# A change to a kernel

A Trainium2 kernel in Tile. Each change is traced through the code before it is run; then its result is given, and at the end why.

## The inputs

From the reference program:

~~~python
D_MODEL = 1024
BATCH = 1
SEQ = 512
DEPTH = 1
CHUNK = 64
D_CONV = 1024
CONV_WIDTH = 3
HEAD_DIM = 64
N_HEADS = 16
D_ATT = N_HEADS * HEAD_DIM
Q_BLOCK = 128
N_GROUPS = 4
EXPERTS_PER_GROUP = 8
N_EXPERTS = N_GROUPS * EXPERTS_PER_GROUP
TOP_K = 2
D_EXPERT = 512
MOE_BLOCK = 256
EPS = 1e-6
SPLITS = (D_CONV, D_CONV, D_CONV, D_ATT, D_ATT, D_ATT, N_HEADS, D_MODEL, D_MODEL)
D_IN_PROJ = sum(SPLITS)
kernel_name = "hybrid_conv_fox_hiermoe_block"
_drawn_inputs = setup_inputs
def setup_inputs(seed: int = 0) -> dict:
    key = jax.random.key(seed)
    ks = jax.random.split(key, 20)
    f32 = jnp.float32
    nrm = lambda k, shape, fan: jax.random.normal(k, shape, f32) * (fan ** -0.5)
    return {
        "x": jax.random.normal(ks[0], (BATCH, SEQ, D_MODEL), f32),
        "norm_mix_g": 1.0 + 0.02 * jax.random.normal(ks[1], (D_MODEL,), f32),
        "w_in": nrm(ks[2], (D_MODEL, D_IN_PROJ), D_MODEL),
        "conv_w": nrm(ks[3], (CONV_WIDTH, D_CONV), CONV_WIDTH),
        "conv_b": 0.01 * jax.random.normal(ks[4], (D_CONV,), f32),
        "b_forget": jax.random.uniform(ks[5], (N_HEADS,), f32, 1.0, 6.0),
        "w_conv_out": nrm(ks[6], (D_CONV, D_MODEL), D_CONV),
        "w_att_out": nrm(ks[7], (D_ATT, D_MODEL), D_ATT),
        "w_out": nrm(ks[8], (D_MODEL, D_MODEL), D_MODEL),
        "norm_ffn_g": 1.0 + 0.02 * jax.random.normal(ks[9], (D_MODEL,), f32),
        "w_router_group": nrm(ks[10], (D_MODEL, N_GROUPS), D_MODEL),
        "w_router_expert": nrm(ks[11], (N_GROUPS, D_MODEL, EXPERTS_PER_GROUP), D_MODEL),
        "w_e_gate": nrm(ks[12], (N_EXPERTS, D_MODEL, D_EXPERT), D_MODEL),
        "w_e_up": nrm(ks[13], (N_EXPERTS, D_MODEL, D_EXPERT), D_MODEL),
        "w_e_down": nrm(ks[14], (N_EXPERTS, D_EXPERT, D_MODEL), D_EXPERT),
        "norm_final_g": 1.0 + 0.02 * jax.random.normal(ks[15], (D_MODEL,), f32),
    }
def setup_inputs(seed=0):
    import zlib
    import numpy as np
    out = dict(_drawn_inputs(seed))
    spreads = {}
    factors = {'conv_b': 4.929, 'norm_final_g': 2.864}
    for name, (base, spread) in spreads.items():
        noise = np.random.default_rng([zlib.crc32(name.encode()), seed]).standard_normal(out[name].shape)
        drawn = base * np.exp(spread * noise) if base else spread * noise
        out[name] = __import__('jax').numpy.asarray(drawn.astype(out[name].dtype))
    for name, factor in factors.items():
        out[name] = (out[name] * factor).astype(out[name].dtype)
    return out
~~~

## The kernel

This version passes the check below. Parts that the changes do not touch are left out, as marked.

~~~python
import math
from contextlib import ExitStack
from itertools import islice
import numpy as np
import concourse.bass as bass
import concourse.bacc as _bacc
import concourse.tile as _tile
from concourse import bass_utils, mybir
from concourse.masks import make_identity
from concourse._compat import with_exitstack
F32 = mybir.dt.float32
F32R = mybir.dt.float32r
BF = mybir.dt.bfloat16
I32 = mybir.dt.int32
U32 = mybir.dt.uint32
AF = mybir.ActivationFunctionType
ALU = mybir.AluOpType
AX = mybir.AxisListType
PSUM = bass.MemoryType.PSUM
DRAM = bass.MemoryType.DRAM
P = 128
T = 512
D = 1024
NK = D // P
NTB = T // P
NH = 16
DH = 64
EPS = 1e-6
CW = 256
NEG = -1e30
BIG = 1 << 16
NB_B = 6
NHALF, XHALF = 5, 1
GRP = 3
# ... lines 35 to 40 left out
def block_kernel(ctx, tc, x, norm_mix_g, w_in, conv_w, conv_b, b_forget, w_conv_out,
# ... lines 42 to 46 left out
    const = ctx.enter_context(tc.tile_pool(name="const", bufs=1))
    dram = ctx.enter_context(tc.tile_pool(name="dram", bufs=1, space=DRAM))
    identf = const.tile([P, P], F32, name="identf")
# ... lines 50 to 62 left out
    psp = ph1.enter_context(tc.tile_pool(name="psp", bufs=2, space=PSUM))
# ... lines 64 to 66 left out
    HK = NK // 2
# ... lines 68 to 70 left out
    def load_w(src, name):
# ... lines 72 to 75 left out
        for i in range(2):
            hl = [t.rearrange("p (k f) -> p k f", k=HK) for t in half(f"{name}_{i}")]
            split(raw[:, i * HK:(i + 1) * HK, :n], hl[0][:, :, :n], hl[1][:, :, :n])
            for r, t in zip(res, hl):
                r.append(t)
        return res
    def blk(t, k, sl):
        return t[k // HK][:, k % HK, sl] if isinstance(t, list) else t[:, k, sl]
    def mm3(ps, lhs, rhs, lsl, rsl):
        i = 0
        for k in range(NK):
            for a, b in ((0, 0), (0, 1), (1, 0)):
                nc.tensor.matmul(ps, blk(lhs[a], k, lsl), blk(rhs[b], k, rsl),
                                 start=i == 0, stop=i == 3 * NK - 1)
                i += 1
    hT = (hpool.tile([P, NK, T], F32R, name="hT_hi"), hpool.tile([P, NK, T], F32R, name="hT_lo"))
    def rsqrt(dst, ss, pool):
        n = ss.shape[-1]
        v = pool.tile([P, n], F32, tag="rs_v", name="rs_v")
        nc.vector.tensor_scalar(v, ss, 1.0 / D, EPS, op0=ALU.mult, op1=ALU.add)
# ... lines 96 to 98 left out
        nc.vector.tensor_single_scalar(y.bitcast(I32), v.bitcast(I32), 1, op=ALU.logical_shift_right)
        nc.vector.tensor_scalar(y.bitcast(I32), y.bitcast(I32), -1.0, float(0x5F3759DF),
                                op0=ALU.mult, op1=ALU.add)
        t = pool.tile([P, n], F32, tag="rs_t", name="rs_t")
        for i in range(3):
            nc.vector.scalar_tensor_tensor(t, y, y, vh, op0=ALU.mult, op1=ALU.mult)
            nc.vector.scalar_tensor_tensor(dst if i == 2 else y, t, 1.5, y, op0=ALU.add, op1=ALU.mult)
    NV = 4 * NK
    cols = const.tile([P, NV], F32, name="cols")
    pre = {}
    with tc.tile_pool(name="s0", bufs=2, side="right") as s0:
        gmix = s0.tile([P, D], F32, name="gmix", bufs=1)
        nc.scalar.dma_start(gmix, norm_mix_g.rearrange("(o d) -> o d", o=1).to_broadcast([P, D]))
        vrow = s0.tile([NV, P], F32, name="vrow", bufs=1)
        for i in range(3):
            nc.gpsimd.dma_start(vrow[i * NK:(i + 1) * NK], conv_w[i].rearrange("(k p) -> k p", p=P))
        nc.gpsimd.dma_start(vrow[3 * NK:4 * NK], conv_b.rearrange("(k p) -> k p", p=P))
        xs = []
        for tb in range(NTB):
            xt = s0.tile([P, D], F32, name=f"xt{tb}", bufs=1)
            nc.sync.dma_start(xt, x[tb * P:(tb + 1) * P])
            xs.append(xt)
            if tb == 1:
                pre["v"] = load_w(w_in[:, COL_V:COL_V + CW], "v0")
        for tb in range(NTB):
            ss = s0.tile([P, 1], F32, tag="ss", name="ss")
            sq = s0.tile([P, D], F32, tag="sq", name="sq")
            nc.scalar.activation(sq, xs[tb], AF.Square, accum_out=ss)
            rstd = s0.tile([P, 1], F32, tag="rstd", name="rstd")
            rsqrt(rstd, ss, s0)
            xn = s0.tile([P, D], F32, tag="xn", name="xn")
            nc.vector.scalar_tensor_tensor(xn, xs[tb], rstd, gmix, op0=ALU.mult, op1=ALU.mult)
            for k4 in range(2):
                pt = psp.tile([P, 4, P], F32, tag="proj", name="pt")
                for k in range(4):
                    kk = 4 * k4 + k
                    nc.tensor.transpose(pt[:, k], xn[:, kk * P:(kk + 1) * P], identf)
                ks, ts_ = slice(4 * k4, 4 * k4 + 4), slice(tb * P, (tb + 1) * P)
                nc.scalar.activation(hT[0][:, ks, ts_], pt, AF.Copy)
                nc.vector.tensor_sub(hT[1][:, ks, ts_], pt, hT[0][:, ks, ts_].bitcast(F32))
        pv = psp.tile([P, T], F32, tag="proj", name="pv")
        nc.tensor.transpose(pv[:, :NV], vrow, identf[:NV, :NV])
        nc.vector.tensor_copy(cols, pv[:, :NV])
    ncd = dram.tile([NH, T], F32, name="ncd")
    with tc.tile_pool(name="fp", bufs=1) as fp:
# ... lines 144 to 153 left out
        nc.scalar.activation(e, az, AF.Exp, scale=-1.0)
# ... lines 155 to 162 left out
        nc.vector.tensor_scalar(acc, s2, 2.0 / 15, 2.0 / 13, op0=ALU.mult, op1=ALU.add)
# ... lines 164 to 176 left out
    opool = ph1.enter_context(tc.tile_pool(name="opool", bufs=1))
    NSG = 2
    sgp = opool.tile([P, NSG, T], F32, name="sgp")
    def gate_units():
        for fb in range(NSG):
            if fb % 2 == 0:
                w = load_w(w_in[:, COL_GA + fb * P:COL_GA + fb * P + CW], f"ga{fb}")
# ... lines 184 to 187 left out
    oT = (opool.tile([P, NK, T], F32R, tag="ohi", name="oT_hi"),
          opool.tile([P, NK, T], F32R, tag="olo", name="oT_lo"))
    PT_OFF = (0, 512, 896, 1152)
    PT_Q0 = (0, 128, 256, 256)
    P_OFF = (0, 128, 384, 768)
    with tc.tile_pool(name="att", bufs=2, side="right") as att, \
            tc.tile_pool(name="ps_s", bufs=2, space=PSUM) as ps_s, \
            tc.tile_pool(name="ps_t", bufs=2, space=PSUM) as ps_t, \
            tc.tile_pool(name="ps_o", bufs=2, space=PSUM) as ps_o:
# ... lines 197 to 199 left out
        for i in range(2):
            pr = (att.tile([P, 1408], F32R, name=f"PThi{i}", bufs=1),
                  att.tile([P, 1408], F32R, name=f"PTlo{i}", bufs=1))
            for a in range(2):
                nc.scalar.activation(pr[a][:, 1152:1280], zt, AF.Copy)
            PTs.append(pr)
        qk = {}
        vv = {}
        def proj_v(g):
            w = pre["v"] if g == 0 else load_w(w_in[:, COL_V + g * CW:COL_V + (g + 1) * CW], f"v{g}")
# ... lines 210 to 212 left out
            for t2 in range(2):
                ps = psp.tile([P, 2, CW], F32, tag="proj", name=f"psv{g}_{t2}")
                for j in range(2):
                    tb = 2 * t2 + j
                    mm3(ps[:, j], hT, w, slice(tb * P, (tb + 1) * P), slice(0, CW))
                for j in range(2):
                    hi, lo = (t[:, 2 * t2:2 * t2 + 2] for t in vv[2 * g + j])
                    pj = ps[:, :, j * P:(j + 1) * P]
                    nc.scalar.activation(hi, pj, AF.Copy)
                    nc.vector.tensor_sub(lo, pj, hi.bitcast(F32))
                yield
        def proj_qk(g):
            for nm, c0 in (("q", COL_Q), ("k", COL_K)):
                w = load_w(w_in[:, c0 + g * CW:c0 + (g + 1) * CW], f"{nm}{g}")
                for j in range(2):
# ... lines 228 to 233 left out
                    nc.scalar.activation(hi, ps, AF.Copy, scale=sc)
                    nc.vector.scalar_tensor_tensor(lo, ps, sc, hi.bitcast(F32),
                                                   op0=ALU.mult, op1=ALU.subtract)
# ... lines 237 to 242 left out
        def scores(h):
# ... lines 244 to 248 left out
            Pt = att.tile([P, 1280], F32, tag="P", name=f"P{h}")
            mx = att.tile([P, NTB], F32, tag="mx", name=f"mx{h}")
            sm = att.tile([P, NTB], F32, tag="sm", name=f"sm{h}")
            for qb in range(NTB):
# ... lines 253 to 259 left out
                nc.vector.tensor_tensor_reduce(Pt[:, P_OFF[qb]:P_OFF[qb] + kw], ps[:, :kw], nct[:, :kw],
                                               1.0, NEG, ALU.add, ALU.max, mx[:, qb:qb + 1])
            nc.vector.tensor_scalar_mul(mx, mx, -1.0)
            for qb in range(NTB):
                kw = (qb + 1) * P
                sl = slice(P_OFF[qb], P_OFF[qb] + kw)
                nc.scalar.activation(Pt[:, sl], Pt[:, sl], AF.Exp, bias=mx[:, qb:qb + 1],
                                     accum_out=sm[:, qb:qb + 1])
            nc.vector.reciprocal(sm, sm)
            for qb in range(NTB):
                kw = (qb + 1) * P
                sl = slice(P_OFF[qb], P_OFF[qb] + kw)
                nc.vector.tensor_scalar_mul(Pt[:, sl], Pt[:, sl], sm[:, qb:qb + 1])
            st[h] = Pt
        def transp(h):
            Pt = st.pop(h)
            PT = PTs[h % 2]
            for kb in range(NTB):
                ps = ps_t.tile([P, T], F32, tag="t", name=f"t{h}_{kb}")
                n = (NTB - kb) * P
                for qb in range(kb, NTB):
                    nc.tensor.transpose(ps[:, (qb - kb) * P:(qb - kb + 1) * P],
                                        Pt[:, P_OFF[qb] + kb * P:P_OFF[qb] + (kb + 1) * P], identf)
                o = PT_OFF[kb] + (P if kb == 3 else 0)
                nc.scalar.activation(PT[0][:, o:o + n], ps[:, :n], AF.Copy)
                nc.vector.tensor_sub(PT[1][:, o:o + n], ps[:, :n], PT[0][:, o:o + n].bitcast(F32))
        def pvmm(h):
# ... lines 287 to 298 left out
            nc.scalar.activation(oT[0][rows, pair], po[rows], AF.Copy)
# ... lines 300 to 323 left out
                pvmm(h)
    x2p = ctx.enter_context(tc.tile_pool(name="x2p", bufs=1, side="right"))
    rt = ctx.enter_context(tc.tile_pool(name="rt", bufs=1, side="right"))
    h2d = dram.tile([T, D], F32, name="h2d")
    gffn = rt.tile([P, D], F32, name="gffn")
    nc.sync.dma_start(gffn, norm_ffn_g.rearrange("(o d) -> o d", o=1).to_broadcast([P, D]))
# ... lines 330 to 356 stand in the diff
    gf = rt.tile([P, 16], F32, name="gf")
    gidx = rt.tile([P, 16], I32, name="gidx")
    with tc.tile_pool(name="mga", bufs=1, side="right") as mga:
# ... lines 360 to 368 stand in the diff
            nc.vector.tensor_single_scalar(vs[:, 0], vi, 8, op=ALU.logical_shift_right)
            nc.vector.tensor_single_scalar(vs[:, 1], vi, 255, op=ALU.bitwise_and)
            for i in range(2):
                nc.vector.tensor_copy(vhl[:, :, i], vs[:, i].unsqueeze(2).to_broadcast([P, NTB, 16]))
            nc.vector.tensor_scalar_add(vhl[:, :, 0], vhl[:, :, 0], -float(BIG // 256))
            m = x2p.tile([P, NK, T], F32, tag="x2", name="m")
            def gated(w_src, src, col, last):
                for c in range(D // CW):
                    if last or 2 * c >= NSG:
                        wg = load_w(w_in[:, col + c * CW:col + (c + 1) * CW], f"g{col}_{c}")
                    wy = load_w(w_src[:, c * CW:(c + 1) * CW], f"y{col}_{c}")
                    for j in range(2):
                        fb = 2 * c + j
                        sl = slice(j * P, (j + 1) * P)
                        if last or fb >= NSG:
                            pg = ps_m.tile([P, T], F32, tag="m", name=f"pg{col}_{fb}")
                            mm3(pg, wg, hT, sl, slice(0, T))
                            sg = mg.tile([P, T], F32, tag="sg", name=f"sg{col}_{fb}")
                            nc.scalar.activation(sg, pg, AF.Sigmoid)
                        else:
                            sg = sgp[:, fb]
                        py = ps_m.tile([P, T], F32, tag="m", name=f"py{col}_{fb}")
                        mm3(py, wy, src, sl, slice(0, T))
                        if not last:
                            nc.vector.tensor_mul(m[:, fb], py, sg)
                        else:
                            nc.vector.tensor_mul(sg, py, sg)
                            nc.vector.tensor_add(m[:, fb], m[:, fb], sg)
                            split(m[:, fb], mT[0][:, fb], mT[1][:, fb])
            gated(w_att_out, oT, COL_GA, False)
            tT = (opool.tile([P, NK, T], F32R, tag="ohi", name="tT_hi"),
                  opool.tile([P, NK, T], F32R, tag="olo", name="tT_lo"))
            for c in range(D // CW):
                pcs = {}
                for nm, col in (("c", COL_C), ("u", COL_U), ("b", COL_B)):
                    w = load_w(w_in[:, col + c * CW:col + (c + 1) * CW], f"{nm}{c}")
                    for j in range(2):
# ... lines 406 to 408 left out
                        if nm == "c":
                            cs = mg.tile([P, T], F32, tag="cs", name=f"cs{fb}")
                            nc.scalar.activation(cs, ps, AF.Copy)
                            pcs[j] = cs
                        elif nm == "u":
                            zz = mg.tile([P, T + 2], F32, tag="zz", name=f"zz{fb}")
                            nc.vector.memset(zz[:, 0:2], 0.0)
                            nc.vector.tensor_mul(zz[:, 2:], ps, pcs[j])
                            acc = mg.tile([P, T], F32, tag="acc", name=f"acc{fb}")
                            cw = [cols[:, i * NK + fb:i * NK + fb + 1] for i in range(3)]
                            cb = cols[:, 3 * NK + fb:3 * NK + fb + 1]
                            nc.scalar.activation(acc, zz[:, 0:T], AF.Identity, bias=cb, scale=cw[0])
                            for i in (1, 2):
                                nc.vector.scalar_tensor_tensor(acc, zz[:, i:i + T], cw[i], acc,
                                                               op0=ALU.mult, op1=ALU.add)
# ... lines 424 to 426 left out
                            nc.vector.tensor_mul(acc, ps, acc)
                            split(acc, tT[0][:, fb], tT[1][:, fb])
            gated(w_conv_out, tT, COL_GC, True)
# ... lines 430 to 435 stand in the diff
            pool = ring[nchunk[0] % len(ring)]
            nchunk[0] += 1
            raw = pool.tile([P, NK * CW], F32, tag="wraw", name=f"raw_{name}")
# ... lines 439 to 442 left out
        def expert_loads():
# ... lines 444 to 446 left out
            for n in range(33):
                if n < 32:
                    yield gate(ORDER[n], 1)
                if n > 0:
                    for i in range(2):
                        yield chunk(w_e_down[ORDER[n - 1], i * CW:(i + 1) * CW], f"d{ORDER[n - 1]}_{i}")
# ... lines 453 to 459 left out
        def prefetch(n):
            for _ in range(n):
                ready.append(next(loads))
        x2 = x2p.tile([P, NTB, D], F32, tag="x2", name="x2")
        with tc.tile_pool(name="xo", bufs=2, side="right") as xo_, \
                tc.tile_pool(name="ps_a", bufs=3, space=PSUM) as ps_a, \
# ... lines 466 to 473 stand in the diff
                mm3(ps, mT, w, slice(tb * P, (tb + 1) * P), slice(0, CW))
                nc.vector.tensor_add(x2[:, tb, cs], ps, x2[:, tb, cs])
                sq = xo_.tile([P, CW], F32, tag="sq", name="sq2")
                nc.scalar.activation(sq, x2[:, tb, cs], AF.Square, accum_out=sst[:, tb, c:c + 1])
            def x2_transp(c, tb):
# ... lines 479 to 511 stand in the diff
                nc.vector.tensor_tensor(pen, iotf[:, 0:4].unsqueeze(1).to_broadcast([P, n, 4]),
                                        gif.to_broadcast([P, n, 4]), op=ALU.not_equal)
# ... lines 514 to 522 stand in the diff
                    nc.vector.max_index(ei8[:, i], me8[:, i], li)
                eif = small([n, 2], "eif")
                nc.vector.tensor_copy(eif, ei8[:, :, 0:2])
                M12 = M12s[:, tt]
                nc.vector.tensor_tensor(M12.rearrange("p n c e -> p (n c) e"),
                                        iotf[:, 0:32].unsqueeze(1).to_broadcast([P, 2 * n, 32]),
                                        eif.rearrange("p n c -> p (n c)").unsqueeze(2).to_broadcast([P, 2 * n, 32]),
                                        op=ALU.is_equal)
                nc.vector.tensor_add(Mb[:, tt], M12[:, :, 0], M12[:, :, 1])
                pr = ps_b.tile([P, n, 32], F32, tag="b", name=f"pr{t0}")
                for i in range(n):
                    for t in range(t0 + i):
                        nc.tensor.matmul(pr[:, i], onesb, Mb[:, t], start=t == 0, stop=False)
                    nc.tensor.matmul(pr[:, i], trib, Mb[:, t0 + i], start=t0 + i == 0, stop=True)
                hb = small([n, 2], "hb")
                nc.vector.tensor_scalar(hb, eif, 16.0, None, op0=ALU.is_ge)
                e16 = e16s[:, tt]
                nc.vector.scalar_tensor_tensor(e16, hb, -16.0, eif, op0=ALU.mult, op1=ALU.add)
                B = small([n, 2, 32], "B", BF)
                for i in range(n):
                    for c in range(2):
                        nc.vector.scalar_tensor_tensor(
                            B[:, i, c].rearrange("p (a b) -> p a b", a=2),
                            iotf[:, 0:16].unsqueeze(1).to_broadcast([P, 2, 16]), e16s[:, t0 + i, c:c + 1],
                            vhl[:, t0 + i], op0=ALU.is_equal, op1=ALU.mult)
                rk = rks[:, tt]
                for i in range(n):
                    for c in range(2):
# ... lines 551 to 568 stand in the diff
                x2_block(o[0], tb, o[1])
            for tb in range(NTB):
                nc.sync.dma_start(x2[:, tb], x[tb * P:(tb + 1) * P])
            for c in range(2):
                o = load_o(c)
                for tb in range(NTB):
                    block(o, tb)
                    if c > 0 or tb > 0:
                        x2_transp(c if tb > 0 else c - 1, (tb - 1) % NTB)
# ... lines 578 to 594 stand in the diff
                    norm_rows(0)
                    norm_rows(1)
                if tb == 3:
                    route(2, 1)
                    norm_rows(2)
# ... lines 600 to 605 stand in the diff
    mo = ctx.enter_context(tc.tile_pool(name="mo", bufs=2, side="right"))
    ps_x = ctx.enter_context(tc.tile_pool(name="ps_x", bufs=2, space=PSUM))
# ... lines 608 to 618 stand in the diff
            out=xgs[p % 2], out_offset=None, in_=h2d,
            in_offset=bass.IndirectOffsetOnAxis(ap=gidx[:, p:p + 1], axis=0),
            bounds_check=T - 1, oob_is_err=False)
    def make_xT(p):
        XT = mo.tile([P, NK, 2, P], F32R, tag="XT", name=f"XT{p}")
        for k4 in range(2):
            pt = ps_x.tile([P, 4, 2, DH], F32, tag="x", name=f"pxt{p}_{k4}")
            for k in range(4):
                kk = 4 * k4 + k
                nc.tensor.transpose(pt[:, k], xgs[p % 2][:, kk * P:(kk + 1) * P], identf)
            s = slice(4 * k4, 4 * k4 + 4)
            nc.scalar.activation(XT[:, s, :, 0:DH], pt, AF.Copy)
            nc.vector.tensor_sub(XT[:, s, :, DH:P], pt, XT[:, s, :, 0:DH].bitcast(F32))
# ... lines 632 to 658 stand in the diff
        gval, den = tiny("gval"), tiny("den")
        nc.vector.reciprocal(gval, sg)
        nc.vector.tensor_scalar_add(den, ee, 1.0)
# ... lines 662 to 668 stand in the diff
        src = wts
        for i in range(3):
            nc.vector.tensor_copy(wb, src)
            nc.vector.tensor_copy(w3[:, i], wb)
# ... lines 673 to 675 left out
        pw = ps_y.tile([P, 48], F32, tag="y", name="pw")
        for tb in range(NTB):
            for c in range(2):
                B3 = mo.tile([P, 3, 16], BF, tag="B3", name="B3")
                nc.vector.scalar_tensor_tensor(B3, iotf[:, 0:16].unsqueeze(1).to_broadcast([P, 3, 16]),
                                               e16s[:, tb, c:c + 1],
                                               w3[:, :, c, tb].unsqueeze(2).to_broadcast([P, 3, 16]),
                                               op0=ALU.is_equal, op1=ALU.mult)
                nc.tensor.matmul(pw, A12[:, tb, c], B3.rearrange("p a b -> p (a b)"),
                                 start=tb == 0 and c == 0, stop=tb == NTB - 1 and c == 1)
        ws_ = mo.tile([P, 16], F32, name="ws_", bufs=1)
        nc.vector.tensor_copy(ws_, pw[:, 0:16])
        for i in (1, 2):
# ... lines 689 to 694 stand in the diff
        nhalf[0] += 1
        hl = [t.rearrange("p (k f) -> p k f", k=2) for t in half(f"{name}_{i}", pool)]
        split(raw[:, 2 * i:2 * i + 2], hl[0], hl[1])
        return hl
    def up_mm(ps, hl, i, XT, j):
        for k in range(2):
            for n in range(2):
                nc.tensor.matmul(ps, XT[:, 2 * i + k, j], hl[n][:, k],
                                 start=i == 0 and k == 0 and n == 0, stop=i == 3 and k == 1 and n == 1)
    def fold(ps, name):
        t = mo.tile([DH, T], F32, tag="t" + name, name="t" + name, bufs=1)
        nc.scalar.activation(t, ps[DH:P], AF.Copy)
        nc.vector.tensor_add(t, t, ps[0:DH])
        return t
    def transpose_h(h):
        hTt = mo.tile([P, 4, DH], F32, tag="hTe", name="hTe")
        pt = ps_x.tile([P, 4, DH], F32, tag="x", name="pht")
        for f in range(4):
            nc.tensor.transpose(pt[:, f], h[:, f * P:(f + 1) * P], identf[:DH, :DH])
        nc.scalar.activation(hTt, pt, AF.Copy)
        return hTt
    def down_mm(hTt, raws, n):
        py = ps_y.tile([DH, T], F32, tag="y", name="py")
# ... lines 718 to 721 left out
    def weigh(Y, e, py, n):
        ns = slice(n * T, (n + 1) * T)
        wcol = wsl[:, e:e + 1]
        nc.scalar.activation(Y[0:DH, ns], py, AF.Copy, scale=wcol)
        nc.vector.scalar_tensor_tensor(Y[DH:P, ns], py, wcol, Y[0:DH, ns].bitcast(F32),
                                       op0=ALU.mult, op1=ALU.subtract)
    def slot_map(e):
        S = mo.tile([P, T], F32R, tag="S", name=f"S{e}", bufs=GRP + 2)
        nc.vector.tensor_scalar(S, iot512, gfd[:, e:e + 1], None, op0=ALU.is_equal)
        return S
    def combine_unit(group, u):
        tb, ns = u // 2, slice(u % 2 * T, (u % 2 + 1) * T)
        ps = ps_k.tile([P, T], F32, tag="k", name="pk")
        for i, (S, Y) in enumerate(group):
            nc.tensor.matmul(ps, S[:, tb * P:(tb + 1) * P], Y[:, ns],
                             start=i == 0, stop=i == len(group) - 1)
        nc.vector.tensor_add(x2[:, tb, ns], ps, x2[:, tb, ns])
    def final(tb):
        ss = mo.tile([P, 1], F32, tag="ss", name="ss")
        o = mo.tile([P, D], F32, tag="XT", name="fo")
        nc.scalar.activation(o, x2[:, tb], AF.Square, accum_out=ss)
        rsqrt(rs2[:, tb:tb + 1], ss, mo)
# ... lines 744 to 750 stand in the diff
    eidd = dram.tile([16, 1], I32, name="eidd")
    def ov_tables():
        def tiny(name, shape, dt=F32):
            return mo.tile(shape, dt, name=name, bufs=1)
        oinit = tiny("oinit", [P, 8], I32)
        nc.vector.memset(oinit, BIG)
        nc.gpsimd.dma_start(ovs.rearrange("(p s) o -> p (s o)", p=P), oinit)
        xt = tiny("xt", [P, 32])
        nc.vector.tensor_scalar(xt, cnt, float(DH), None, op0=ALU.is_gt)
        for i in range(2, 8):
            nc.vector.scalar_tensor_tensor(xt, cnt, float(DH * i), xt, op0=ALU.is_gt, op1=ALU.add)
        zr = tiny("zr", [P, 32])
        nc.vector.memset(zr, 0.0)
        incl = tiny("incl", [P, 32])
        nc.vector.tensor_tensor_scan(incl, xt, zr, 0.0, op0=ALU.add, op1=ALU.add)
        ioto = tiny("ioto", [16, 1], I32)
        nc.gpsimd.iota(ioto, pattern=[[0, 1]], base=0, channel_multiplier=1)
        iotof = tiny("iotof", [16, 1])
        nc.vector.tensor_copy(iotof, ioto)
        eid = tiny("eid", [16, 1])
        le = tiny("le", [16, 32])
        nc.vector.tensor_scalar(le, incl[:16], iotof, 0.0, op0=ALU.is_le, op1=ALU.add, accum_out=eid)
        eidi = tiny("eidi", [16, 1], I32)
        nc.vector.tensor_scalar_min(eidi, eid, 31.0)
        nc.gpsimd.dma_start(eidd, eidi)
        novi = tiny("novi", [1, 1], I32)
        nc.vector.tensor_copy(novi, incl[0:1, 31:32])
        st = tiny("st", [P, 32])
        nc.vector.tensor_sub(st, incl, xt)
        sa = tiny("sa", [P, NTB, 2])
        jk = tiny("jk", [P, 32])
        for tb in range(NTB):
            for c in range(2):
                nc.vector.scalar_tensor_tensor(jk, st, float(DH), M12s[:, tb, c], op0=ALU.mult, op1=ALU.mult,
                                               accum_out=sa[:, tb, c:c + 1])
        lo = tiny("lo", [P, NTB, 2])
        nc.vector.tensor_scalar(lo, rks, float(DH), float(BIG), op0=ALU.is_lt, op1=ALU.mult)
        nc.vector.scalar_tensor_tensor(sa, rks, -float(DH), sa, op0=ALU.add, op1=ALU.add)
        sai = tiny("sai", [P, NTB, 2], I32)
        nc.vector.tensor_add(sai, sa, lo)
        vals = tiny("vals", [P, NTB, 2], I32)
        nc.gpsimd.iota(vals, pattern=[[P, NTB], [T, 2]], base=0, channel_multiplier=1)
        for tb in range(NTB):
            for c in range(2):
                nc.gpsimd.indirect_dma_start(
                    out=ovs, out_offset=bass.IndirectOffsetOnAxis(ap=sai[:, tb, c:c + 1], axis=0),
                    in_=vals[:, tb, c:c + 1], in_offset=None, bounds_check=1023, oob_is_err=False)
        return novi
    def ov_loop(novi):
        nov = nc.values_load(novi[0:1, 0:1], min_val=0, max_val=15,
                             skip_runtime_bounds_check_because="at most 1023 // 64 tiles")
        nc.gpsimd.dma_start(wtd.rearrange("(c b p) o -> p (c b o)", c=2, p=P), wts)
        with tc.For_i(0, nov, 1) as o:
            def tiny(name, dt=F32):
                return mo.tile([DH, 1], dt, name="o_" + name, bufs=1)
            si = tiny("si", I32)
            nc.gpsimd.dma_start(si, ovs[bass.ds(o * DH, DH)])
            ei = mo.tile([1, 1], I32, name="o_ei", bufs=1)
            nc.sync.dma_start(ei, eidd[bass.ds(o, 1)])
            er = nc.sync.value_load(ei[0:1, 0:1], min_val=0, max_val=31)
            sff, gff, gii, wo = tiny("sff"), tiny("gff"), tiny("gii", I32), tiny("wo")
            nc.vector.tensor_copy(sff, si)
            nc.vector.tensor_scalar(gff, sff, float(T), -float(T), op0=ALU.is_ge, op1=ALU.mult)
# ... lines 814 to 820 stand in the diff
                bounds_check=T - 1, oob_is_err=False)
            nc.gpsimd.indirect_dma_start(
                out=wo, out_offset=None, in_=wtd, in_offset=bass.IndirectOffsetOnAxis(ap=si[:, 0:1], axis=0),
                bounds_check=2 * T - 1, oob_is_err=False)
            So = mo.tile([DH, T], F32, tag="S", name="o_S", bufs=GRP + 2)
            nc.vector.tensor_scalar(So, iot512[:DH], gff, None, op0=ALU.is_equal)
            xT = mo.tile([P, NK, DH], F32, tag="S", name="o_xT", bufs=GRP + 2)
            for k4 in range(2):
                pt = ps_x.tile([P, 4, DH], F32, tag="x", name="pto")
                for k in range(4):
                    nc.tensor.transpose(pt[:, k], xo[:, (4 * k4 + k) * P:(4 * k4 + k + 1) * P], identf[:DH, :DH])
                nc.vector.tensor_copy(xT[:, 4 * k4:4 * k4 + 4], pt)
            def wload(src, i):
                raw = mo.tile([P, NK * CW], F32, tag="XT", name="raw_o")
# ... lines 835 to 839 left out
            for src in (w_e_gate, w_e_up):
# ... lines 841 to 843 left out
                    for k in range(4):
                        nc.tensor.matmul(ps[:DH], xT[:, 4 * i + k], w[:, k],
                                         start=i == 0 and k == 0, stop=i == 1 and k == 3)
                t = mo.tile([DH, T], F32, tag="ta" if src is w_e_gate else "tu", name="to", bufs=1)
# ... lines 848 to 854 stand in the diff
                py = down_mm(hTo, wd, n)
                nc.scalar.activation(yo[:, n * T:(n + 1) * T], py, AF.Copy, scale=wo)
            for tb in range(NTB):
                for n in range(2):
                    ns = slice(n * T, (n + 1) * T)
                    ps = ps_k.tile([P, T], F32, tag="k", name="pko")
                    nc.tensor.matmul(ps, So[:, tb * P:(tb + 1) * P], yo[:, ns], start=True, stop=True)
# ... lines 862 to 877 stand in the diff
        ov_loop(ov_tables())
    with tc.manual_schedule():
        raw = take()
# ... lines 881 to 885 left out
        for n, e in enumerate(ORDER):
            j, p = n % 2, n // 2
            XT = XTs[p]
# ... lines 889 to 891 left out
                for _ in range(min(k, quota)):
                    combine_unit(full, units.pop(0))
                    quota -= 1
# ... lines 895 to 900 stand in the diff
                hTt = transpose_h(prev[1])
            gs.append(split_half(raw, 1, f"g{e}b"))
            some_units(1)
            raws = [take(), take()] if prev is not None else None
            raw = take()
# ... lines 906 to 912 stand in the diff
            raw = take()
            us += [split_half(raw, i, f"u{e}b") for i in range(2)]
            if prev is not None:
                weigh(Y, ep, py, 0)
# ... lines 917 to 919 left out
            if prev is not None:
                py = down_mm(hTt, raws, 1)
                S = slot_map(ep)
                weigh(Y, ep, py, 1)
# ... lines 924 to 932 left out
            for i in range(4):
                up_mm(pu, us[i], i, XT, j)
# ... lines 935 to 939 left out
            if prev is not None:
                group.append((S, Y))
# ... lines 942 to 945 left out
            prev = (e, u)
        hTt = transpose_h(prev[1])
        gfin = load_gfin()
# ... lines 949 to 955 stand in the diff
        group.append((S, Y))
        for u in range(2 * NTB):
            combine_unit(group, u)
            if u % 2:
                final(u // 2)
_INS = ["x", "norm_mix_g", "w_in", "conv_w", "conv_b", "b_forget", "w_conv_out", "w_att_out", "w_out",
        "norm_ffn_g", "w_router_group", "w_router_expert", "w_e_gate", "w_e_up", "w_e_down",
        "norm_final_g"]
_OUTS = [((1, 512, 1024), "float32")]
def kernel(**inputs):
# ... lines 966 to 972 left out
    for name in _INS:
        a = _np.ascontiguousarray(inputs[name])
        arrays[f"in_{name}_dram"] = a
        args.append(nc.dram_tensor(f"in_{name}_dram", a.shape, _mybir.dt.from_np(a.dtype), kind="ExternalInput").ap())
    for i, (shape, dtype) in enumerate(_OUTS):
        dt = _mybir.dt.from_np(_np.dtype(dtype))
        args.append(nc.dram_tensor(f"out_{i}_dram", shape, dt, kind="ExternalOutput").ap())
# ... lines 980 to 983 left out
~~~

## The check

Each version is built for the chip and then run in the instruction-level simulator with its race detector on. The run must end, and the outputs must be finite and agree with the reference within bounds. A version can fail by a data race, a semaphore race, a deadlock, NaN or inf, wrong values, a read of memory that it has not written, or a refusal by the build. The simulator fills memory that was never written with NaN and refuses most reads of bytes that still belong to an earlier tile. Tile gives a tile its slot at its first write; tiles of one tag take their slots in the order in which the code first writes them, while other ready work may be reordered; a deadlock over slots is found when the kernel is built.

## Change 1, to the kernel above

~~~diff
--- before.py
+++ after.py
@@ -330,27 +330,31 @@
     wr = rt.tile([P, NK, 36], F32, name="wr")
     gcol = rt.tile([P, NK], F32, name="gcol")
     nc.gpsimd.dma_start(gcol, norm_ffn_g.rearrange("(k p) -> p k", p=P))
-    nc.gpsimd.dma_start(wr[:, :, 0:4], w_router_group.rearrange("(k p) g -> p k g", p=P))
+    nc.gpsimd.dma_start(wr[:, :, 32:36], w_router_group.rearrange("(k p) g -> p k g", p=P))
     for g in range(4):
-        nc.gpsimd.dma_start(wr[:, :, 4 + 8 * g:12 + 8 * g], w_router_expert[g].rearrange("(k p) e -> p k e", p=P))
+        nc.gpsimd.dma_start(wr[:, :, 8 * g:8 * g + 8], w_router_expert[g].rearrange("(k p) e -> p k e", p=P))
     for k in range(NK):
         nc.vector.tensor_scalar_mul(wr[:, k], wr[:, k], gcol[:, k:k + 1])
-    iotf = rt.tile([P, P], F32, name="iotf")
+    iot512 = rt.tile([P, T], F32, name="iot512")
+    iotf = iot512[:, 0:P]
     vhl = rt.tile([P, NTB, 2, 16], F32, name="vhl")
     onesb = rt.tile([P, P], BF, name="onesb")
     nc.vector.memset(onesb, 1.0)
     trib = rt.tile([P, P], BF, name="trib")
     nc.gpsimd.affine_select(out=trib, in_=onesb, pattern=[[1, P]], compare_op=ALU.is_gt,
                             fill=0.0, base=0, channel_multiplier=-1)
-    gl = rt.tile([P, NTB, 8], F32, name="gl")
-    nc.vector.memset(gl, NEG)
+    gl = rt.tile([P, NTB, 4], F32, name="gl")
+    mg8s = rt.tile([P, NTB, 8], F32, name="mg8s")
+    me8s = rt.tile([P, NTB, 8], F32, name="me8s")
+    ngm = rt.tile([P, NTB], F32, name="ngm")
+    sg = rt.tile([P, NTB], F32, name="sg")
+    cnt = rt.tile([P, 32], F32, name="cnt")
+    cmi = rt.tile([P, 1], I32, name="cmi")
     Mb = rt.tile([P, NTB, 32], BF, name="Mb")
     M12s = rt.tile([P, NTB, 2, 32], F32, name="M12s")
     A12 = rt.tile([P, NTB, 2, P], BF, name="A12")
     rks = rt.tile([P, NTB, 2], F32, name="rks")
     e16s = rt.tile([P, NTB, 2], F32, name="e16s")
-    les = rt.tile([P, NTB, 2], F32, name="les")
-    gmx = rt.tile([P, NTB], F32, name="gmx")
     rs2 = rt.tile([P, NTB], F32, name="rs2")
     sst = rt.tile([P, NTB, 4], F32, name="sst")
     vf = rt.tile([P, 16], F32, name="vf")
@@ -360,9 +364,9 @@
         mT = (mga.tile([P, NK, T], F32R, name="mT_hi"), mga.tile([P, NK, T], F32R, name="mT_lo"))
         with tc.tile_pool(name="mg", bufs=2, side="right") as mg, \
                 tc.tile_pool(name="ps_m", bufs=4, space=PSUM) as ps_m:
-            ioti = mg.tile([P, P], I32, name="ioti", bufs=1)
-            nc.gpsimd.iota(ioti, pattern=[[1, P]], base=0, channel_multiplier=0)
-            nc.vector.tensor_copy(iotf, ioti)
+            ioti = mg.tile([P, T], I32, tag="sg", name="ioti")
+            nc.gpsimd.iota(ioti, pattern=[[1, T]], base=0, channel_multiplier=0)
+            nc.vector.tensor_copy(iot512, ioti)
             vi = mg.tile([P, NTB], I32, name="vi", bufs=1)
             nc.gpsimd.iota(vi, pattern=[[P, NTB]], base=0, channel_multiplier=1)
             vs = mg.tile([P, 2, NTB], I32, name="vs", bufs=1)
@@ -430,6 +434,7 @@
         ph1.close()
         wrawb = ctx.enter_context(tc.tile_pool(name="wrawb", bufs=NB_B))
         whx = ctx.enter_context(tc.tile_pool(name="whx", bufs=XHALF))
+        xtp = ctx.enter_context(tc.tile_pool(name="xtp", bufs=1))
         ring = [wrawb] * NB_B + [wraw] * 2
         nchunk = [0]
         def chunk(src, name):
@@ -466,8 +471,9 @@
                 tc.tile_pool(name="ps_b", bufs=4, space=PSUM) as ps_b, \
                 tc.tile_pool(name="ps_c", bufs=2, space=PSUM) as ps_c:
             NCH = D // CW
-            x2T = xo_.tile([P, NK, T], F32, name="x2T", bufs=1)
-            la = xo_.tile([36, T], F32, name="la", bufs=1)
+            x2T = [xtp.tile([P, 2, T], F32, tag=f"xt{c}", name=f"x2T{c}") for c in range(NCH)]
+            la = xo_.tile([40, T], F32, name="la", bufs=1)
+            nc.vector.memset(la[32:40], NEG)
             def x2_block(c, tb, w):
                 cs = slice(c * CW, (c + 1) * CW)
                 ps = ps_a.tile([P, CW], F32, tag="a", name=f"px{c}_{tb}")
@@ -479,33 +485,41 @@
                 pt = ps_b.tile([P, 2, P], F32, tag="b", name="pt2")
                 for k in range(2):
                     nc.tensor.transpose(pt[:, k], x2[:, tb, c * CW + k * P:c * CW + (k + 1) * P], identf)
-                nc.scalar.activation(x2T[:, 2 * c:2 * c + 2, tb * P:(tb + 1) * P], pt, AF.Copy)
+                nc.scalar.activation(x2T[c][:, :, tb * P:(tb + 1) * P], pt, AF.Copy)
+            def gain_rows(tb, c0, c1):
+                nc.vector.tensor_mul(h2s[tb][:, c0:c1], x2[:, tb, c0:c1], gffn[:, c0:c1])
             def norm_rows(tb):
                 ss = xo_.tile([P, 1], F32, tag="ss2", name="ss2")
                 nc.vector.reduce_sum(ss, sst[:, tb], axis=AX.X)
                 rsqrt(rs2[:, tb:tb + 1], ss, xo_)
-                h2 = xo_.tile([P, D], F32, tag="h2", name="h2")
-                nc.vector.scalar_tensor_tensor(h2, x2[:, tb], rs2[:, tb:tb + 1], gffn, op0=ALU.mult, op1=ALU.mult)
-                nc.gpsimd.dma_start(h2d[tb * P:(tb + 1) * P], h2)
+                h2 = h2s[tb]
+                nc.scalar.activation(h2, h2, AF.Copy, scale=rs2[:, tb:tb + 1])
+                nc.scalar.dma_start(h2d[tb * P:(tb + 1) * P], h2)
+                nc.vector.scalar_tensor_tensor(ngm[:, tb:tb + 1], mg8s[:, tb, 0:1], -1.0, rs2[:, tb:tb + 1],
+                                               op0=ALU.mult, op1=ALU.mult)
+                eg = xo_.tile([P, 4], F32, tag="eg", name="eg")
+                nc.scalar.activation(eg, gl[:, tb], AF.Exp, bias=ngm[:, tb:tb + 1], scale=rs2[:, tb:tb + 1],
+                                     accum_out=sg[:, tb:tb + 1])
+            xgs = []
             pslot = ps_c.tile([P, 32], F32, tag="slot", name="pslot", bufs=1)
             def route(t0, n):
                 tt = slice(t0, t0 + n)
                 ts_ = slice(t0 * P, (t0 + n) * P)
                 def small(shape, name, dt=F32):
                     return xo_.tile([P] + shape, dt, tag=f"{name}{n}", name=f"{name}_{t0}", bufs=1)
-                pb = ps_b.tile([36, n * P], F32, tag="b", name=f"plb{t0}")
+                pb = ps_b.tile([40, n * P], F32, tag="b", name=f"plb{t0}")
                 for k in range(HK, NK):
-                    nc.tensor.matmul(pb, wr[:, k], x2T[:, k, ts_], start=k == HK, stop=k == NK - 1)
-                lt = xo_.tile([36, n * P], F32, tag=f"lt{n}", name=f"lt{t0}", bufs=1)
-                nc.vector.tensor_add(lt, pb, la[:, ts_])
-                pl = ps_b.tile([P, n, 36], F32, tag="b", name=f"pl{t0}")
+                    nc.tensor.matmul(pb[0:36], wr[:, k], x2T[k // 2][:, k % 2, ts_], start=k == HK, stop=k == NK - 1)
+                lt = xo_.tile([40, n * P], F32, tag=f"lt{n}", name=f"lt{t0}", bufs=1)
+                nc.vector.tensor_add(lt[0:32], pb[0:32], la[0:32, ts_])
+                nc.vector.tensor_add(lt[32:40], pb[32:40], la[32:40, ts_])
+                pl = ps_b.tile([P, n, 40], F32, tag="b", name=f"pl{t0}")
                 for i in range(n):
-                    nc.tensor.transpose(pl[:, i], lt[:, i * P:(i + 1) * P], identf[:36, :36])
-                nc.vector.tensor_copy(gl[:, tt, 0:4], pl[:, :, 0:4])
-                mg8, gi8 = small([n, 8], "mg8"), small([n, 8], "gi8", U32)
+                    nc.tensor.transpose(pl[:, i], lt[:, i * P:(i + 1) * P], identf[:40, :40])
+                mg8, gi8 = mg8s[:, tt], small([n, 8], "gi8", U32)
                 for i in range(n):
-                    nc.vector.max(mg8[:, i], gl[:, t0 + i])
-                    nc.vector.max_index(gi8[:, i], mg8[:, i], gl[:, t0 + i])
+                    nc.vector.max(mg8[:, i], pl[:, i, 32:40])
+                    nc.vector.max_index(gi8[:, i], mg8[:, i], pl[:, i, 32:40])
                 gif = small([n, 1], "gif")
                 nc.vector.tensor_copy(gif, gi8[:, :, 0:1])
                 pen = small([n, 4], "pen")
@@ -514,9 +528,9 @@
                 lem = small([n, 4, 8], "lem")
                 for i in range(n):
                     nc.vector.scalar_tensor_tensor(lem[:, i], pen[:, i].unsqueeze(2).to_broadcast([P, 4, 8]), NEG,
-                                                   pl[:, i, 4:36].rearrange("p (g e) -> p g e", g=4),
+                                                   pl[:, i, 0:32].rearrange("p (g e) -> p g e", g=4),
                                                    op0=ALU.mult, op1=ALU.add)
-                me8, ei8 = small([n, 8], "me8"), small([n, 8], "ei8", U32)
+                me8, ei8 = me8s[:, tt], small([n, 8], "ei8", U32)
                 for i in range(n):
                     li = lem[:, i].rearrange("p g e -> p (g e)")
                     nc.vector.max(me8[:, i], li)
@@ -551,18 +565,17 @@
                         junk = small([32], "junk")
                         nc.vector.scalar_tensor_tensor(junk, pr[:, i], 1.0, M12[:, i, c], op0=ALU.mult,
                                                        op1=ALU.mult, accum_out=rk[:, i, c:c + 1])
-                sl, ov = small([n, 2], "sl"), small([n, 2], "ov")
+                sl, inb = small([n, 2], "sl"), small([n, 2], "inb")
                 nc.vector.scalar_tensor_tensor(sl, hb, float(DH), rk, op0=ALU.mult, op1=ALU.add)
-                nc.vector.tensor_scalar(ov, rk, float(DH), float(BIG), op0=ALU.is_ge, op1=ALU.mult)
-                nc.vector.tensor_add(sl, sl, ov)
+                nc.vector.tensor_scalar(inb, rk, float(DH), None, op0=ALU.is_lt)
                 for i in range(n):
                     for c in range(2):
                         tb = t0 + i
-                        nc.vector.tensor_scalar(A12[:, tb, c], iotf, sl[:, i, c:c + 1], None, op0=ALU.is_equal)
+                        nc.vector.tensor_scalar(A12[:, tb, c], iotf, sl[:, i, c:c + 1], inb[:, i, c:c + 1],
+                                                op0=ALU.is_equal, op1=ALU.mult)
                         nc.tensor.matmul(pslot, A12[:, tb, c], B[:, i, c],
                                          start=tb == 0 and c == 0, stop=tb == NTB - 1 and c == 1)
-                nc.gpsimd.tensor_copy(gmx[:, tt], mg8[:, :, 0])
-                nc.gpsimd.tensor_copy(les[:, tt], me8[:, :, 0:2])
+                nc.vector.tensor_copy(gl[:, tt], pl[:, :, 32:36])
             def load_o(c):
                 return c, load_w(w_out[:, c * CW:(c + 1) * CW], f"o{c}")
             def block(o, tb):
@@ -578,17 +591,25 @@
             o2 = load_o(2)
             o3 = load_o(3)
             prefetch(8)
+            h2s = {}
             for tb in range(NTB):
                 block(o2, tb)
+                h2s[tb] = xo_.tile([P, D], F32, tag="h2", name="h2")
+                gain_rows(tb, 0, 3 * CW)
                 if tb == 0:
                     x2_transp(1, NTB - 1)
                     pa = ps_b.tile([36, T], F32, tag="b", name="pla")
                     for k in range(HK):
-                        nc.tensor.matmul(pa, wr[:, k], x2T[:, k], start=k == 0, stop=k == HK - 1)
-                    nc.vector.tensor_copy(la, pa)
+                        nc.tensor.matmul(pa, wr[:, k], x2T[k // 2][:, k % 2], start=k == 0, stop=k == HK - 1)
+                    nc.vector.tensor_copy(la[0:36], pa)
+                    for i in range(2):
+                        xg = xtp.tile([P, D], F32, tag=f"xt{i}", name=f"xg{i}")
+                        nc.gpsimd.memset(xg, 0.0)
+                        xgs.append(xg)
                 else:
                     x2_transp(3, tb - 1)
                 block(o3, tb)
+                gain_rows(tb, 3 * CW, D)
                 x2_transp(2, tb)
                 if tb == 2:
                     route(0, 2)
@@ -600,6 +621,13 @@
             x2_transp(3, 3)
             route(3, 1)
             norm_rows(3)
+            pc = ps_b.tile([P, 32], F32, tag="b", name="pc")
+            for tb in range(NTB):
+                nc.tensor.matmul(pc, onesb, Mb[:, tb], start=tb == 0, stop=tb == NTB - 1)
+            nc.vector.tensor_copy(cnt, pc)
+            cmx = xo_.tile([P, 1], F32, name="cmx", bufs=1)
+            nc.vector.reduce_max(cmx, cnt, axis=AX.X)
+            nc.vector.tensor_copy(cmi, cmx)
             nc.vector.tensor_scalar(vf, pslot[:, 0:16], 256.0, float(BIG), op0=ALU.mult, op1=ALU.add)
             nc.vector.tensor_add(gidx, pslot[:, 16:32], vf)
             nc.vector.tensor_add(gf, pslot[:, 16:32], vf)
@@ -608,11 +636,6 @@
     ps_g = ctx.enter_context(tc.tile_pool(name="ps_g", bufs=2, space=PSUM))
     ps_y = ctx.enter_context(tc.tile_pool(name="ps_y", bufs=2, space=PSUM))
     ps_k = ctx.enter_context(tc.tile_pool(name="ps_k", bufs=2, space=PSUM))
-    xgs = []
-    for i in range(2):
-        xg = mo.tile([P, D], F32, name=f"xg{i}", bufs=1)
-        nc.gpsimd.memset(xg, 0.0)
-        xgs.append(xg)
     XTs = {}
     def gather(p):
         nc.gpsimd.indirect_dma_start(
@@ -632,27 +655,15 @@
         XTs[p] = XT
     gather(0)
     gather(1)
-    iot512 = mo.tile([P, T], F32, name="iot512", bufs=1)
-    i512 = mo.tile([P, T], I32, tag="XT", name="i512")
-    nc.gpsimd.iota(i512, pattern=[[1, T]], base=0, channel_multiplier=0)
-    nc.vector.tensor_copy(iot512, i512)
     gfd = mo.tile([P, 32], F32, name="gfd", bufs=1)
     wsl = mo.tile([DH, 32], F32, name="wsl", bufs=1)
     wts = mo.tile([P, 2, NTB], F32, name="wts", bufs=1)
     wtd = dram.tile([2 * T, 1], F32, name="wtd")
-    def slot_weights():
-        for j in range(2):
-            for r in range(2):
-                nc.vector.tensor_copy(gfd[r * DH:(r + 1) * DH, j * 16:(j + 1) * 16], gf[j * DH:(j + 1) * DH])
+    def token_weights():
         def tiny(name, n=NTB, dt=F32):
             return mo.tile([P, n], dt, name=name, bufs=1)
-        ngm, sg, dd = tiny("ngm"), tiny("sg"), tiny("dd")
-        nc.vector.scalar_tensor_tensor(ngm, gmx, -1.0, rs2, op0=ALU.mult, op1=ALU.mult)
-        eg = tiny("eg")
-        for tb in range(NTB):
-            nc.scalar.activation(eg, gl[:, tb, 0:4], AF.Exp, bias=ngm[:, tb:tb + 1], scale=rs2[:, tb:tb + 1],
-                                 accum_out=sg[:, tb:tb + 1])
-        nc.vector.tensor_sub(dd, les[:, :, 1], les[:, :, 0])
+        dd = tiny("dd")
+        nc.vector.tensor_sub(dd, me8s[:, :, 1], me8s[:, :, 0])
         nc.vector.tensor_mul(dd, dd, rs2)
         ee = tiny("ee")
         nc.scalar.activation(ee, dd, AF.Exp)
@@ -662,7 +673,10 @@
         nc.vector.reciprocal(den, den)
         nc.vector.tensor_mul(wts[:, 0], gval, den)
         nc.vector.tensor_mul(wts[:, 1], wts[:, 0], ee)
-        nc.gpsimd.dma_start(wtd.rearrange("(c b p) o -> p (c b o)", c=2, p=P), wts)
+    def slot_weights():
+        for j in range(2):
+            for r in range(2):
+                nc.vector.tensor_copy(gfd[r * DH:(r + 1) * DH, j * 16:(j + 1) * 16], gf[j * DH:(j + 1) * DH])
         w3 = mo.tile([P, 3, 2, NTB], F32, name="w3", bufs=1)
         wb = mo.tile([P, 2, NTB], BF, name="wb", bufs=1)
         r = mo.tile([P, 2, NTB], F32, name="wr_", bufs=1)
@@ -689,6 +703,13 @@
             nc.vector.tensor_add(ws_, ws_, pw[:, 16 * i:16 * i + 16])
         for j in range(2):
             nc.vector.tensor_copy(wsl[:, j * 16:(j + 1) * 16], ws_[j * DH:(j + 1) * DH])
+    ny = [0]
+    def y_tile(name):
+        i = ny[0] % (GRP + 2)
+        ny[0] += 1
+        if i < GRP:
+            return mo.tile([P, D], F32R, tag="Y", name=name, bufs=GRP)
+        return xtp.tile([P, D], F32R, tag=f"xt{i - GRP + 2}", name=name)
     nhalf = [0]
     def split_half(raw, i, name):
         pool = whl if nhalf[0] % (NHALF + XHALF) < NHALF else whx
@@ -744,7 +765,7 @@
         nc.vector.scalar_tensor_tensor(o, x2[:, tb], rs2[:, tb:tb + 1], gfin, op0=ALU.mult, op1=ALU.mult)
         nc.sync.dma_start(out[tb * P:(tb + 1) * P], o)
     def load_gfin():
-        gfin = mo.tile([P, D], F32, tag="Y", name="gfin", bufs=GRP + 2)
+        gfin = xtp.tile([P, D], F32, tag="xt0", name="gfin")
         nc.gpsimd.dma_start(gfin, norm_final_g.rearrange("(o d) -> o d", o=1).to_broadcast([P, D]))
         return gfin
     ovs = dram.tile([1024, 1], I32, name="ovs")
@@ -814,7 +835,7 @@
             nc.vector.tensor_add(gff, gff, sff)
             nc.vector.tensor_copy(gii, gff)
             nc.vector.memset(wo, 0.0)
-            xo = mo.tile([DH, D], F32, tag="Y", name="o_x", bufs=GRP + 2)
+            xo = mo.tile([DH, D], F32, tag="Y", name="o_x", bufs=GRP)
             nc.vector.memset(xo, 0.0)
             nc.gpsimd.indirect_dma_start(
                 out=xo, out_offset=None, in_=h2d, in_offset=bass.IndirectOffsetOnAxis(ap=gii[:, 0:1], axis=0),
@@ -848,7 +869,7 @@
                 nc.scalar.activation(t, ps[:DH], AF.Silu if src is w_e_gate else AF.Copy)
                 gu.append(t)
             nc.vector.tensor_mul(gu[1], gu[1], gu[0])
-            yo = mo.tile([DH, D], F32, tag="Y", name="o_y", bufs=GRP + 2)
+            yo = mo.tile([DH, D], F32, tag="Y", name="o_y", bufs=GRP)
             hTo = transpose_h(gu[1])
             wd = [wload(w_e_down, 0), wload(w_e_down, 1)]
             for n in range(2):
@@ -862,16 +883,7 @@
                     nc.vector.tensor_add(x2[:, tb, ns], ps, x2[:, tb, ns])
     def take():
         return ready.pop(0) if ready else next(loads)
-    cnt = mo.tile([P, 32], F32, name="cnt", bufs=1)
-    pc = ps_y.tile([P, 32], F32, tag="y", name="pc")
-    for tb in range(NTB):
-        nc.tensor.matmul(pc, onesb, Mb[:, tb], start=tb == 0, stop=tb == NTB - 1)
-    nc.vector.tensor_copy(cnt, pc)
-    cmx = mo.tile([P, 1], F32, name="cmx", bufs=1)
-    nc.vector.reduce_max(cmx, cnt, axis=AX.X)
-    cmi = mo.tile([P, 1], I32, name="cmi", bufs=1)
-    nc.vector.tensor_copy(cmi, cmx)
-    slot_weights()
+    token_weights()
     cmv = nc.values_load(cmi[0:1, 0:1], min_val=0, max_val=T,
                          skip_runtime_bounds_check_because="a count of tokens")
     with tc.If(cmv > DH):
@@ -895,6 +907,8 @@
             pg = ps_g.tile([P, T], F32, tag="g", name=f"pg{e}")
             for i in range(2):
                 up_mm(pg, gs[i], i, XT, j)
+            if n == 0:
+                slot_weights()
             raw = take()
             gs.append(split_half(raw, 0, f"g{e}b"))
             if prev is not None:
@@ -906,7 +920,7 @@
             us = [split_half(raw, i, f"u{e}a") for i in range(2)]
             if prev is not None:
                 ep = prev[0]
-                Y = mo.tile([P, D], F32R, tag="Y", name=f"Y{ep}", bufs=GRP + 2)
+                Y = y_tile(f"Y{ep}")
                 py = down_mm(hTt, raws, 0)
             for i in range(2, 4):
                 up_mm(pg, gs[i], i, XT, j)
@@ -949,7 +963,7 @@
         for u in units:
             combine_unit(full, u)
         raws = [take(), take()]
-        Y = mo.tile([P, D], F32R, tag="Y", name="Yl", bufs=GRP + 2)
+        Y = y_tile("Yl")
         S = slot_map(prev[0])
         for h in range(2):
             weigh(Y, prev[0], down_mm(hTt, raws, h), h)
~~~

### Trace

1. The diff, hunk by hunk.
- `wr` columns move: experts to 0:32, groups to 32:36. `iotf` becomes a view of the new `iot512` in `rt`. `gl` shrinks to 4 columns and loses its `NEG` memset. `mg8s`, `me8s`, `ngm`, `sg`, `cnt`, `cmi` are new in `rt`; `les` and `gmx` go.
- `ioti` grows to [P, 512] int32 under tag `sg` of `mg`.
- New pool `xtp`, `bufs=1`.
- `x2T` becomes four [P, 2, 512] tiles, tags `xt0` to `xt3`. `la` grows to 40 partitions, with `la[32:40]` set to `NEG`.
- `gain_rows` is new, `norm_rows` scales `h2s[tb]` in place and takes over the group softmax. In `route`, `pb`, `lt` and `pl` grow from 36 to 40, the matmul writes `pb[0:36]`, and two adds read `pb[0:32]` and `pb[32:40]`.
- `lem` reads `pl[:, i, 0:32]`; `me8` is a view of `me8s`.
- The overflow mask `ov` becomes the multiplier `inb`; `gl` is copied at the end of `route`.
- `h2s[tb]` (tag `h2`) is allocated in the last `tb` loop; `xg0` and `xg1` take tags `xt0` and `xt1`.
- The `cnt`, `cmx`, `cmi` block moves into the `xo` scope.
- The old `xgs`, `iot512` and `i512` leave `mo`; `slot_weights` splits off `token_weights` and loses the `wtd` store.
- `y_tile` deals `Y` over three `mo` slots plus `xt2` and `xt3`; `gfin` takes `xt0`; `o_x` and `o_y` use `bufs=GRP`; `slot_weights()` moves to `n == 0` of the expert loop.

2. Column order of `wr`. Groups at 32:36 and experts at `8 * g:8 * g + 8` cover 0 to 35, so all 36 columns are written before `tensor_scalar_mul`. The logits then lie on partitions 0 to 31 (experts) and 32 to 35 (groups). The readers `pl[:, i, 0:32]` and `pl[:, :, 32:36]` agree with that order.

3. `la`. `nc.vector.memset(la[32:40], NEG)` writes partitions 32 to 39, starting on a quadrant. At `tb == 0`, `nc.vector.tensor_copy(la[0:36], pa)` overwrites 0 to 35 from `pa`, a [36, 512] tile written whole by four matmuls. Partitions 36 to 39 keep `NEG`, so all 40 rows of `la` have a writer.

4. `pb` in `route`: who writes partitions 36 to 39? The tile is `ps_b.tile([40, n * P], F32, tag="b", ...)`. Its only writer is
`nc.tensor.matmul(pb[0:36], wr[:, k], x2T[k // 2][:, k % 2, ts_], start=k == HK, stop=k == NK - 1)`.
`wr[:, k]` is [128, 36], so for k = 4, 5, 6, 7 the output names partitions 0 to 35. The first call is `route(0, 2)` at `tb == 2`: `pb` is [40, 256].
The first add, `tensor_add(lt[0:32], pb[0:32], la[0:32, ts_])`, reads written rows only. The second, `tensor_add(lt[32:40], pb[32:40], la[32:40, ts_])`, reads partitions 32 to 39.

5. Does the matmul zero the rest of the quadrant? The Trainium skill, "PSUM — Partial Sum Buffer", states that `first_mm` clears status bits and not data, and that partitions of a written quadrant beyond M keep their old data on trn2. With M = 36, rows 36 to 39 of `pb` are therefore not written by the group. No memset or copy of `pb` stands between the `tile()` line and the add; those lines are printed in the diff without a gap.

6. What do those rows hold? Tag `b` has four one-bank slots. Tiles of the tag first written before `plb0`: `pt2` for the seven `x2_transp` calls of the `c` loop, one more at `tb == 0`, then `pla`, then `x2_transp(2, 0)`, `(3, 0)`, `(2, 1)`, `(3, 1)`, `(2, 2)`. Each `pt2` is [128, 2, 128] fp32, 256 columns on all 128 partitions, and `pb` spans 256 columns. With more than a dozen earlier tiles over four slots, the slot is a reused one. Partitions 36 to 39 of it hold bytes of an earlier tile (`pla` too covers only 36 partitions, so under it lies older data still). Adding `NEG` might mask a finite leftover in value, but the simulator refuses the read itself. This read happens on every schedule, at the first `route`, as a refusal and not as NaN.

7. Could the build stop first, by a deadlock on tag `h2`? The pool has `bufs=2`. `h2s[0]` and `h2s[1]` take both slots at `gain_rows(0, ...)` and `gain_rows(1, ...)`. `h2s[2]` is first written at `tb == 2`, before `route(0, 2)` and `norm_rows(0)` in the code, and needs a slot freed by the `h2d` store in `norm_rows(0)`. That store needs `rs2[:, 0]` from `sst[:, 0]`, complete after `block(o3, 0)`, and `gain_rows(0, 768, 1024)`. None of these reads `h2s[2]`, nor does `route`, and other ready work may be reordered ahead of the waiting write. `h2s[3]` waits likewise on `norm_rows(1)`. No cycle follows from the printed lines.

8. Tags `xt0` and `xt1`. `x2T[0]` and `x2T[1]` are last read by the `pa` matmuls, k = 0 to 3, so `k // 2` is 0 or 1. `route` uses k = 4 to 7, tiles 2 and 3. The memsets of `xg0` and `xg1` follow the `pa` group, so the slots come free. Both shapes are 4096 bytes per partition. `Y` number 3 and 4 of each five take `xt2` and `xt3`, free after `route(3, 1)`. `gfin` takes `xt0` after the expert loop; the gather calls inside that loop are partly left out.

9. Operand rules. In the second add only `la[32:40]` is an SBUF input, beside one PSUM input, all starting at partition 32. `max` reads one PSUM tensor with 8 columns. `max_index(gi8, mg8, pl[...])` has one PSUM input. `A12` now takes two pointer scalars, `sl` and `inb`, both fp32, meeting the same-dtype rule. `pl` is at most 2 × 40 × 4 = 320 bytes, inside a bank.

10. New names. `mg8s`, `gl` and `me8s` are written per block by `route(0, 2)`, `route(2, 1)`, `route(3, 1)`, each ahead of the matching `norm_rows`. `sg` gets column `tb` from `accum_out`; the local `sg` in `gated` does not rebind it. `wtd` is still stored in `ov_loop` before its gather. `inb` zeroes the `A12` row when `rk >= 64`, as `ov` did. `slot_weights()` at `n == 0` writes `gfd` and `wsl` before `slot_map` and `weigh`, first called at `n == 1`.

11. Space. `rt` grows by about 1.5 KiB and `xtp` adds 16 KiB, while `xo` loses 16 KiB and `mo` loses `xg`, `iot512` and two `Y` slots, 18 KiB. The total cannot be formed, since several pools are left out.

12. Weighing. The read of `pb[32:40]` against a writer of `pb[0:36]` is certain on every schedule and comes in `route(0, 2)`, before any changed code of the expert phase. A build deadlock on `h2` or on the `xt` tags would come earlier but is not shown by the printed lines. The forecast is a refused read of PSUM rows 36 to 39 that still belong to an earlier tile.

Verdict before the run: it reads memory that it has not written, or goes out of bounds (chance of passing: 4 in 100).

### Result

The version read memory that it had not written, or went out of bounds.

~~~text
RuntimeError: Attempt to read data for psum tensor plb0_5074 (id: 264) accessed memory that's potentially conflicting with
  - pt2_4970 (line 485, id: 257)
~~~

## Trying a fix

Steps 4 to 6 found this: `plb0` is the `pb` of `route(0, 2)`, and rows 36 to 39 still belong to a `pt2`. A repair must take those rows of `lt` from `la`; filling `pb` would mean another PSUM write before the matmuls.

~~~diff
--- before.py
+++ after.py
@@ -512,6 +512,6 @@
                     nc.tensor.matmul(pb[0:36], wr[:, k], x2T[k // 2][:, k % 2, ts_], start=k == HK, stop=k == NK - 1)
                 lt = xo_.tile([40, n * P], F32, tag=f"lt{n}", name=f"lt{t0}", bufs=1)
-                nc.vector.tensor_add(lt[0:32], pb[0:32], la[0:32, ts_])
-                nc.vector.tensor_add(lt[32:40], pb[32:40], la[32:40, ts_])
+                nc.vector.tensor_copy(lt[32:40], la[32:40, ts_])
+                nc.vector.tensor_add(lt[0:36], pb[0:36], la[0:36, ts_])
                 pl = ps_b.tile([P, n, 40], F32, tag="b", name=f"pl{t0}")
                 for i in range(n):
~~~

The add now reads only the 36 rows of `pb` that the matmuls write, and the copy gives rows 36 to 39 of `lt` the value `NEG`. Rows 32 to 35 are written twice, in order, on VectorE; all 40 rows are defined before the transpose. No tile is added, so space is unchanged. The remaining risk is a fault in the later, so far unreached expert phase, above all the `xtp` slots. A pass is likely. Chance of passing: 86 in 100.

The patched version passed the check.

The pass confirms that no read of unwritten `pb` rows is left; the patched version was not run on a chip. The patch cures the fault and keeps the 40-row layout, giving up only the split of the add at row 32. No other printed place needs the same mend. "A repair must take those rows of `lt` from `la`; filling `pb` would mean another PSUM write before the matmuls" is false in both halves: a 40-column stationary operand, its last four columns zeroed, would fill the rows in the matmuls themselves.

## Why change 1 failed

The Trainium skill, "PSUM — Partial Sum Buffer", states that partitions of a written quadrant beyond the matmul's output keep their data, so the simulator still counts those bytes as an earlier tile's. Before the change `pb` had 36 rows, all written.

On a chip (not run) likely only the checker objects: a `pt2` holds transposed finite `x2` values, and with `NEG` added they cannot win the group `max`.

The trace in hindsight. Steps 4 to 6 decided it. Step 11 is off: "`rt` grows by about 1.5 KiB"; the printed shapes give 1536 + 420 − 112 = 1844 bytes, about 1.8 KiB, before padding. The version was built and ran, so the doubts of a build deadlock on `h2` or the `xt` tags, and of space, are settled; the patched version keeps those tags and passes. Step 8 (`gfin` on `xt0`) and step 10 ("first called at `n == 1`") rested partly on left-out lines of the expert loop.

To carry over. When a tile, in PSUM or SBUF, is made larger than what an instruction writes of it, compare the rows and columns each reader slices with those that all its earlier writers together name. A constant added from another operand does not make the unwritten part readable.
